# A change to a kernel

A Trainium2 kernel in Tile for eight cores. Each change is traced through the code before it is run; then its result is given, and at the end why.

## The inputs

From the reference program:

~~~python
D_MODEL = 1024
BATCH = 1
SEQ = 1024
DEPTH = 1
DEC_BATCH = 1
DEC_SEQ = 2048
PAST_LEN = 128
D_MIX = 2 * D_MODEL
D_FOURIER = D_MIX // 4
N_FGROUPS = 8
F_GROUP = D_FOURIER // N_FGROUPS
D_SSM = D_MIX - D_FOURIER
HEAD_DIM = 64
N_HEADS = D_SSM // HEAD_DIM
N_BC_GROUPS = 4
HEADS_PER_GROUP = N_HEADS // N_BC_GROUPS
D_STATE = 128
D_CONV = 5
CONV_PAD = D_CONV // 2
CONV_DIM = D_SSM + 2 * N_BC_GROUPS * D_STATE
CHUNK = 128
D_PLE = 256
D_IN_PROJ = 2 * D_FOURIER + D_SSM + CONV_DIM + 2 * N_HEADS
EPS = 1e-6
kernel_name = 'hybrid_fnet_ssd_bidir_encoder'
_drawn_inputs = setup_float32
def setup_float32(seed: int = 0) -> dict:
    key = jax.random.key(0)
    ks = jax.random.split(key, 20)
    nrm = jax.random.normal
    return {
        'x_prompt': nrm(ks[0], (BATCH, SEQ, D_MODEL), jnp.float32),
        'x_sample': nrm(ks[1], (DEC_BATCH, DEC_SEQ, D_MODEL), jnp.float32),
        'p_prompt': nrm(ks[2], (DEPTH, BATCH, SEQ, D_PLE), jnp.float32),
        'p_sample': nrm(ks[3], (DEPTH, DEC_BATCH, DEC_SEQ, D_PLE), jnp.float32),
        'norm_w': 1.0 + 0.02 * nrm(ks[4], (DEPTH, D_MODEL), jnp.float32),
        'w_in': nrm(ks[5], (DEPTH, D_MODEL, D_IN_PROJ), jnp.float32) * D_MODEL ** -0.5,
        'w_fmix': nrm(ks[6], (DEPTH, N_FGROUPS, F_GROUP, F_GROUP), jnp.float32) * F_GROUP ** -0.5,
        'conv_w': nrm(ks[7], (DEPTH, D_CONV, CONV_DIM), jnp.float32) * D_CONV ** -0.5,
        'conv_b': 0.02 * nrm(ks[8], (DEPTH, CONV_DIM), jnp.float32),
        'a_log_f': jnp.log(jax.random.uniform(ks[9], (DEPTH, N_HEADS), jnp.float32, 1.0, 16.0)),
        'a_log_b': jnp.log(jax.random.uniform(ks[10], (DEPTH, N_HEADS), jnp.float32, 1.0, 16.0)),
        'dt_bias_f': _dt_bias(ks[11]),
        'dt_bias_b': _dt_bias(ks[12]),
        'd_skip': 1.0 + 0.1 * nrm(ks[13], (DEPTH, N_HEADS), jnp.float32),
        'ssd_norm_w': 1.0 + 0.02 * nrm(ks[14], (DEPTH, D_SSM), jnp.float32),
        'w_out': nrm(ks[15], (DEPTH, D_MIX, D_MODEL), jnp.float32) * D_MIX ** -0.5,
        'w_ple_in': nrm(ks[16], (DEPTH, D_PLE, D_MODEL), jnp.float32) * D_PLE ** -0.5,
        'w_ple_gate': nrm(ks[17], (DEPTH, D_MODEL, D_MODEL), jnp.float32) * D_MODEL ** -0.5,
        'final_norm_w': 1.0 + 0.02 * nrm(ks[18], (D_MODEL,), jnp.float32),
    }
def setup_float32(seed=0):
    import zlib
    import numpy as np
    out = dict(_drawn_inputs(seed))
    spreads = {}
    factors = {'norm_w': 3.143,
     'conv_b': 9.105,
     'ssd_norm_w': 16.015,
     'final_norm_w': 8.399,
     'd_skip': 8.0}
    for name, (base, spread) in spreads.items():
        noise = np.random.default_rng([zlib.crc32(name.encode()), seed]).standard_normal(out[name].shape)
        drawn = base * np.exp(spread * noise) if base else spread * noise
        out[name] = __import__('jax').numpy.asarray(drawn.astype(out[name].dtype))
    for name, factor in factors.items():
        out[name] = (out[name] * factor).astype(out[name].dtype)
    return out
def setup_inputs():
    return {k: jnp.asarray(v).astype(jnp.bfloat16) for k, v in setup_float32(0).items()}
~~~

## The kernel

This version passes the check below. Parts that the changes do not touch are left out, as marked.

~~~python
import numpy as np
import ml_dtypes
import concourse.bass as bass
import concourse.tile as tile
from concourse import mybir
BF = mybir.dt.bfloat16
F32 = mybir.dt.float32
ACTF = mybir.ActivationFunctionType
ALU = mybir.AluOpType
PSUM = bass.MemoryType.PSUM
EPS = 1e-6
ALLC = [list(range(8))]
def input_shard_spec():
    return {}
def _consts(nc):
# ... lines 16 to 19 left out
    masks = nc.inline_tensor(m.astype(bf), name="c_masks")
# ... lines 21 to 33 left out
    return masks, dft, dftp, chan
def kernel(tc, ins, outs):
    nc = tc.nc
    V, S, G, T = nc.vector, nc.scalar, nc.gpsimd, nc.tensor
# ... lines 38 to 42 left out
    es = ExitStack()
    with es:
        const = es.enter_context(tc.sbuf_pool(name="const", bufs=1))
        ov = es.enter_context(tc.sbuf_pool(name="ov", bufs=1))
        work = es.enter_context(tc.sbuf_pool(name="work", bufs=2))
        psA = es.enter_context(tc.psum_pool(name="psA", bufs=2))
        psB = es.enter_context(tc.psum_pool(name="psB", bufs=2))
        psC = es.enter_context(tc.psum_pool(name="psC", bufs=2))
        psD = es.enter_context(tc.psum_pool(name="psD", bufs=2))
        KB = 1024
        W = ov.tile([128, 8, 774], BF, name="W", offset=56 * KB)
        win = ins["w_in"]
        xTs = {}
        def load_xT(o, b):
            xT = ov.tile([128, 8, 512], BF, name="xT", bufs=2, offset=69 * KB)
            nc.sync.dma_start_transpose(out=xT[:], in_=o.x[0, b * 512:(b + 1) * 512, :])
            xTs[o.q, b] = xT
        xtoks = {}
        def load_xtok(o, b, eng=None):
            for i in range(4):
                xt = xtoks[o.q, b, i] = const.tile([128, 1024], BF, name="xtok", bufs=4)
                (eng or nc.sync).dma_start(out=xt[:], in_=o.x[0, b * 512 + i * 128:b * 512 + (i + 1) * 128, :])
        def wseg(eng, o, n, src):
            eng.dma_start(out=W[:, :, o:o + n],
                          in_=win[0, :, bass.ds(src, n)].rearrange("(k p) n -> p k n", p=128))
        class Q:
            pass
        qs = []
        for q, (xn, pn, N, si) in enumerate(seqs):
            o = Q()
            o.x, o.p, o.N, o.nch, o.nb, o.q = ins[xn], ins[pn], N, N // 128, N // 512, q
            qs.append(o)
        P, M = qs
        normw = const.tile([128, 8], BF, name="normw")
        normwf = const.tile([128, 8], F32, name="normwf")
        masks = const.tile([128, 6, 128], BF, name="masks")
        U, LO, SUF, PRE, ID, ONE = [masks[:, i, :] for i in range(6)]
        nh = const.tile([128, 4], F32, name="nh")
        def wscale(lo, hi):
            for k in range(8):
                V.tensor_scalar(W[:, k, lo:hi], W[:, k, lo:hi], normwf[:, k:k + 1], None, ALU.mult)
        def load_start():
            load_xT(M, 0)
            nc.scalar.dma_start(out=normw[:], in_=ins["norm_w"][0, :].rearrange("(k p) -> p k", p=128),
                                allow_slow_non_contiguous=True)
            load_xtok(M, 0, nc.scalar)
            wseg(nc.scalar, 0, 128, 2560 + 192 * pid)
            nc.scalar.dma_start(out=masks[:], in_=c_masks[:])
            wseg(nc.sync, 128, 64, 2560 + 128 + 192 * pid)
            wseg(nc.sync, 192, 64, 512 + 64 * pid)
            wseg(nc.sync, 256, 128, 4096 + 128 * grp)
            wseg(nc.sync, 384, 128, 4608 + 128 * grp)
            wseg(nc.sync, 512, 192, 1024 + 192 * pid)
            wseg(nc.sync, 704, 64, 64 * pid)
            wseg(nc.sync, 768, 3, 5120 + 3 * pid)
            wseg(nc.sync, 771, 3, 5144 + 3 * pid)
            V.tensor_copy(normwf[:], normw[:])
            G.memset(nh[:], -0.5)
            wscale(0, 128)
            wscale(128, 256)
            wscale(256, 384)
            wscale(384, 512)
            wscale(512, 774)
        dtb = Aneg = dsk = cwT = cbr = diag = Gm = None
        def setup2():
            nonlocal dtb, Aneg, dsk, cwT, cbr, diag
            cwr = const.tile([5, 448], BF, name="cwr")
            cw = ins["conv_w"]
            cb = ins["conv_b"]
            csegs = [(0, 192, 192 * pid), (192, 128, 1536 + 128 * grp), (320, 128, 2048 + 128 * grp)]
            cbr = const.tile([1, 448], BF, name="cbr")
            for o, n, src in csegs:
                G.dma_start(out=cwr[:, o:o + n], in_=cw[0, :, bass.ds(src, n)])
                G.dma_start(out=cbr[:, o:o + n], in_=cb[0:1, bass.ds(src, n)])
            cwT = const.tile([128, 4, 6], F32, name="cwT")
            diag = const.tile([128, 4, 5, 128], BF, name="diag")
            for i, (o, n) in enumerate([(0, 128), (128, 64), (192, 128), (320, 128)]):
                pt = psB.tile([128, 2, 8], BF, tag="b", name="pt_cw")
                T.transpose(pt[0:n, 0, 0:5], cwr[:, o:o + n], masks[0:5, 4, 0:5])
                T.transpose(pt[0:n, 1, 0:1], cbr[:, o:o + n], masks[0:1, 4, 0:1])
                V.tensor_copy(cwT[0:n, i, 0:5], pt[0:n, 0, 0:5])
                V.tensor_copy(cwT[0:n, i, 5:6], pt[0:n, 1, 0:1])
                for k in range(5):
                    G.tensor_scalar(diag[0:n, i, k, 0:n], masks[0:n, 4, 0:n], cwT[0:n, i, k:k + 1], None, ALU.mult)
            hv = const.tile([128, 15], BF, name="hv")
            for i, nm in enumerate(["dt_bias_f", "dt_bias_b", "a_log_f", "a_log_b", "d_skip"]):
                G.dma_start(out=hv[:, 3 * i:3 * i + 3],
                            in_=ins[nm][0:1, bass.ds(3 * pid, 3)].partition_broadcast(128))
            dtb = const.tile([128, 6], F32, name="dtb")
            V.tensor_copy(dtb[:], hv[:, 0:6])
            Aneg = const.tile([128, 6], F32, name="Aneg")
            S.activation(Aneg[:], hv[:, 6:12], ACTF.Exp)
            V.tensor_scalar(Aneg[:], Aneg[:], -1.0, None, ALU.mult)
            dsk = const.tile([128, 3], F32, name="dsk")
            V.tensor_copy(dsk[:], hv[:, 12:15])
        def setup3():
            nonlocal Gm
            wf = const.tile([64, 64], BF, name="wf")
            G.dma_start(out=wf[:], in_=ins["w_fmix"][0, bass.ds(pid, 1), :, :].rearrange("o c d -> (o c) d"))
            chan = const.tile([64, 128], BF, name="chan")
            G.dma_start(out=chan[:], in_=c_chan[:])
            pg = psB.tile([128, 128], F32, tag="b", name="pg")
            T.matmul(pg[64:128, 0:64], chan[:, 0:64], wf[:], start=True, stop=True)
            T.matmul(pg[64:128, 64:128], chan[:, 64:128], wf[:], start=True, stop=True)
            Gm = const.tile([128, 2, 4, 256], BF, name="Gm")
            lay = [[(0, 1), (0, 1), (1, 1), (1, 1)], [(0, 1), (1, 1), (1, 1), (0, -1)],
                   [(0, 1), (0, -1), (1, 1), (1, -1)], [(0, 1), (1, -1), (1, 1), (0, 1)]]
            for q, N in enumerate((1024, 2048)):
                for c in range(4):
                    for i, (w, sg) in enumerate(lay[c]):
                        S.mul(Gm[64:128, q, c, 64 * i:64 * i + 64], pg[64:128, 64 * w:64 * w + 64],
                                        float(sg) / float(np.sqrt(N)))
        dft = ov.tile([128, 4, 4, 2, 512], BF, name="dft", offset=0)
        dftp = const.tile([128, 4, 2, 2, 256], BF, name="dftp")
        wple = const.tile([128, 2, 1024], BF, name="wple")
        ssw = const.tile([128, 16], BF, name="ssw")
        fnw = const.tile([128, 1024], BF, name="fnw")
        L = {}
        def load_dft():
            for c in range(4):
                nc.sync.dma_start(out=dft[:, c], in_=c_dft[:, c])
            nc.sync.dma_start(out=dftp[:], in_=c_dftp[:])
        def load_small():
            G.memset(ssw[:], 1.0)
            snv = ins["ssd_norm_w"][0, :].rearrange("(r f) -> f r", f=192)
            sswv = ssw[:].rearrange("p (r two) -> p r two", two=2)
            nc.sync.dma_start(out=sswv[:, :, 0], in_=snv[0:128, :], allow_slow_non_contiguous=True)
            nc.sync.dma_start(out=sswv[0:64, :, 1], in_=snv[128:192, :], allow_slow_non_contiguous=True)
            nc.sync.dma_start(out=wple[:], in_=ins["w_ple_in"][0].rearrange("(k p) n -> p k n", p=128))
            nc.sync.dma_start(out=fnw[:], in_=ins["final_norm_w"][:].unsqueeze(0).partition_broadcast(128))
        def load_wout():
            wout = L["wout"] = ov.tile([128, 16, 1024], BF, name="wout", offset=0)
            wo = ins["w_out"]
            for r in range(8):
                b = 512 + 192 * r
                nc.sync.dma_start(out=wout[:, 2 * r, :], in_=wo[0, b:b + 128, :])
                nc.sync.dma_start(out=wout[0:64, 2 * r + 1, :], in_=wo[0, b + 128:b + 192, :])
                nc.sync.dma_start(out=wout[64:128, 2 * r + 1, :], in_=wo[0, 64 * r:64 * r + 64, :])
        def load_wgate():
            wgate = L["wgate"] = ov.tile([128, 8, 1024], BF, name="wgate", offset=32 * KB)
            nc.sync.dma_start(out=wgate[:], in_=ins["w_ple_gate"][0].rearrange("(k p) n -> p k n", p=128))
        for o in qs:
            q, N = o.q, o.N
            off = 32 * KB
            def big(shape, dt, name, nbytes):
                nonlocal off
                if q == 0:
                    return const.tile(shape, dt, name=name)
                t = ov.tile(shape, dt, name=name, offset=off)
                off += nbytes
                return t
            o.C = big([128, N], BF, f"C{q}", 2 * N)
            o.u = big([128, N + 4], BF, f"u{q}", 2 * N + 64)
            o.sz = big([128, o.nch, 256], BF, f"sz{q}", 512 * o.nch)
            o.Sb = big([128, o.nch, 192], BF, f"Sb{q}", 384 * o.nch)
            V.memset(o.u[:, 0:2], 0.0)
            V.memset(o.u[:, N + 2:N + 4], 0.0)
            o.dt = const.tile([128, o.nch, 6], F32, name=f"dt{q}")
            o.a = const.tile([128, o.nch, 6], BF, name=f"a{q}")
            o.ey = const.tile([128, o.nch, 6], F32, name=f"ey{q}")
            o.dec = const.tile([128, o.nch, 6], F32, name=f"dec{q}")
# ... lines 204 to 232 stand in the diff
                S.copy(dst, src)
            pend.clear()
        def in_proj(o, b):
            rstd, rrow = o.rs[b]
            xT = xTs[o.q, b]
            pr = o.pr[b] = const.tile([128, 3, 516], BF, name="projr", bufs=3)
            if b == 0:
                V.memset(pr[:, :, 0:2], 0.0)
            else:
                G.tensor_copy(pr[:, :, 0:2], o.pr[b - 1][:, :, 512:514])
            if b == o.nb - 1:
                V.memset(pr[:, :, 514:516], 0.0)
            for t in range(4):
                pp = psA.tile([128, 512], F32, tag="a", name="pp")
                for k in range(8):
# ... lines 248 to 255 stand in the diff
                for k in range(8):
                    T.matmul(pp[:], xT[:, k, i * 128:(i + 1) * 128], W[:, k, 512:774], start=(k == 0), stop=(k == 7))
# ... lines 258 to 267 stand in the diff
                pc = psB.tile([128, 512], F32, tag="b", name="pc")
                for k in range(5):
                    T.matmul(pc[:], diag[:, 2 + t, k, :], pr[:, 1 + t, k:k + 512],
                             start=(k == 0), stop=(k == 4))
                if t == 0:
                    o.B[b] = work.tile([128, 512], BF, name="Bc")
                    dst = o.B[b][:]
# ... lines 275 to 280 stand in the diff
                pc = psB.tile([128, 192], F32, tag="b", name="pcx")
                T.matmul(pc[:], masks[0:1, 5, :], cbr[:, 0:192], start=True, stop=False, skip_group_check=True)
                for k in range(5):
                    T.matmul(pc[:, 0:128], pr[:, 0, i * 128 + k:i * 128 + k + 128], diag[:, 0, k, :],
                             start=False, stop=(k == 4), skip_group_check=True)
                for k in range(5):
# ... lines 287 to 293 stand in the diff
                hs = slice(3 * d, 3 * d + 3)
                T.matmul(pd[:, 0, :, hs], m_in, o.a[:, cs, hs], start=True, stop=True, skip_group_check=True)
                T.matmul(pd[:, 1, :, hs], m_ex, o.a[:, cs, hs], start=True, stop=True, skip_group_check=True)
            T.matmul(pd[:, 2], ONE, o.a[:, cs, :], start=True, stop=True, skip_group_check=True)
            S.activation(o.ey[:, cs, :], pd[:, 0], ACTF.Exp)
            S.activation(o.dec[:, cs, :], pd[:, 2], ACTF.Exp)
            wgt = work.tile([128, 4, 2, 6], BF, name="wgt")
            S.activation(wgt[:, :, 1, :], pd[:, 1], ACTF.Exp)
            V.tensor_tensor(wgt[:, :, 1, :], wgt[:, :, 1, :], o.dt[:, cs, :], ALU.mult)
            V.tensor_copy(wgt[:, :, 0, :], o.dt[:, cs, :])
            pb = psB.tile([128, 4, 128], BF, tag="b", name="pb")
            for i in range(4):
                c = b * 4 + i
                T.transpose(pb[:, i, :], o.B[b][:, i * 128:(i + 1) * 128], ID)
            Bt = work.tile([128, 4, 128], BF, name="Bt")
            S.copy(Bt[:], pb[:])
            pcb = psC.tile([128, 4, 128], F32, tag="c", name="pcb")
            for i in range(4):
                c = b * 4 + i
                T.matmul(pcb[:, i, :], o.B[b][:, i * 128:(i + 1) * 128], o.C[:, c * 128:(c + 1) * 128],
                         start=True, stop=True)
            cbm = work.tile([128, 4, 2, 128], BF, name="cbm")
            V.tensor_tensor(cbm[:], pcb[:].unsqueeze(2).to_broadcast([128, 4, 2, 128]),
                            masks[:, 0:2, :].unsqueeze(1).to_broadcast([128, 4, 2, 128]), ALU.mult)
# ... lines 318 to 333 stand in the diff
                V.tensor_tensor(GG[:], E[:].unsqueeze(1).to_broadcast([128, 2, 3, 128]),
                                cbm[:, i].unsqueeze(2).to_broadcast([128, 2, 3, 128]), ALU.mult)
                XX = work.tile([128, 2, 6, 64], BF, name="XX")
                xsv = o.xs[b][:, i, :].rearrange("p (h d) -> p h d", h=3)
                V.tensor_tensor(XX[:].rearrange("p v (d h) e -> p (v d) h e", d=2),
                                xsv.unsqueeze(1).to_broadcast([128, 4, 3, 64]),
                                wgt[:, i].rearrange("p v (d h) -> p (v d) h", d=2).unsqueeze(3).to_broadcast([128, 4, 3, 64]),
# ... lines 341 to 349 stand in the diff
                    for d in range(2):
                        T.matmul(py[:, 64 * h:64 * h + 64], GG[:, d, h, :], XX[:, 0, 3 * d + h, :],
                                 start=False, stop=(d == 1), skip_group_check=True)
                yd = o.ysend[:, c, 0:192]
                if c == 0:
# ... lines 355 to 362 stand in the diff
                if c < o.nch - 1:
                    for h in range(3):
                        hs = slice(64 * h, 64 * h + 64)
                        V.scalar_tensor_tensor(o.hf[:, hs], o.hf[:, hs], o.dec[:, c, h:h + 1], pS[:, hs],
                                               ALU.mult, ALU.add)
                    o.Hf = work.tile([128, 192], BF, name="Hf")
# ... lines 369 to 385 stand in the diff
            for c in range(4):
                for kh in range(nkt // 2):
                    pz = psB.tile([128, 2, 256], F32, tag="b", name="pz")
                    for kt in range(2):
                        s0 = 2 + c + 512 * (2 * kh + kt)
                        T.matmul(pz[:, kt], o.u[64:128, s0:s0 + 509:4], Gm[64:128, o.q, c, :], start=True, stop=True)
                    if (c + kh) % 2:
                        S.copy(Z[:, c, 2 * kh:2 * kh + 2, :], pz[:])
                    else:
                        V.tensor_copy(Z[:, c, 2 * kh:2 * kh + 2, :], pz[:])
        def fourierK(o):
            nkt = o.N // 512
            Z = o.Z
            tab = dft if nkt == 4 else dftp
            for j in range(nkt):
                pf = psB.tile([128, 256], F32, tag="b", name="pf")
                for half in range(2):
                    lst = [(c, kt, s) for c in ((0, 2), (1, 3))[half] for kt in range(nkt) for s in range(2)]
                    for n, (c, kt, s) in enumerate(lst):
                        k0 = 128 * j
                        T.matmul(pf[:, 128 * half:128 * half + 128],
                                 tab[:, c, kt, s, k0:k0 + 128],
                                 Z[:, c, kt, 128 * s:128 * s + 128],
# ... lines 409 to 418 stand in the diff
            if c == o.nch - 1:
                V.tensor_copy(o.hb[:], o.Sb[:, c, :])
            else:
                for h in range(3):
                    hs = slice(64 * h, 64 * h + 64)
                    V.scalar_tensor_tensor(o.hb[:, hs], o.hb[:, hs], o.dec[:, c, 3 + h:4 + h], o.Sb[:, c, hs],
# ... lines 425 to 430 stand in the diff
                hstep(o, hi - 1)
                hstep(o, hi - 2)
            for c in range(hi - 1, lo - 1, -1):
                ys = o.ysend[:, c, 0:192]
                hstep(o, c - 2)
                if c < o.nch - 1:
                    po = psD.tile([128, 3, 64], F32, tag="d", name="po")
                    T.matmul(po[:].rearrange("p h d -> p (h d)"), o.C[:, c * 128:(c + 1) * 128],
                             o.Hb.pop(c)[:], start=True, stop=True)
                    t = work.tile([128, 3, 64], BF, name="tb")
# ... lines 441 to 446 stand in the diff
                S.activation(sqs[:], o.ysend[:, c, 0:192], ACTF.Square,
                             accum_out=o.ysend[:, c, 256:258].bitcast(F32))
        def a2a(o, half, rnd):
            if rnd == 1:
                Y = work.tile([128, 8, 258], BF, name="Y", bufs=1)
            else:
                Y = ov.tile([128, 8, 258], BF, name="YA", offset=64 * KB)
            with tc.collective(replica_groups=ALLC, shared_outs=[Y[:]], sems=1) as cc:
                (recv,) = cc.sems
                inc = cc.remote_dma_broadcast_einops(Y[:].bitcast(mybir.dt.int32), o.ysend[:, 8 * half:8 * half + 8, :].bitcast(mybir.dt.int32), remote_sem=recv,
                                                     rearrange="R p S f -> S p R f")
                cc.wait_inc(recv, 16, acquire=[Y[:]])
            return Y
        def body(late, o, half, Y):
            wout, wgate = L["wout"], L["wgate"]
            xr = ov.tile([128, 1024], BF, name="xr", offset=83 * KB)
            row = (8 * half + pid) * 128
            nc.sync.dma_start(out=xr[:], in_=o.x[0, bass.ds(row, 128), :])
            pr = late.tile([128, 256], BF, name="pr", bufs=1)
            nc.sync.dma_start(out=pr[:], in_=o.p[0, 0, bass.ds(row, 128), :])
            sv = Y[:, :, 256:258].bitcast(F32).rearrange("p (g t) o -> p g (t o)", t=2)
            gs = late.tile([128, 4], F32, name="gs")
            V.tensor_tensor(gs[:], sv[:, :, 0], sv[:, :, 1], ALU.add)
            V.tensor_scalar(gs[:], gs[:], 1.0 / 384, EPS, ALU.mult, ALU.add)
# ... lines 471 to 476 stand in the diff
                for i in range(4):
                    kk = q4 * 4 + i
# ... lines 479 to 484 stand in the diff
                T.transpose(pt[:, i, :], pr[:, 128 * i:128 * i + 128], ID)
            S.copy(pT[:], pt[:])
            h = ov.tile([128, 1024], F32, name="h", offset=73 * KB)
            hb = ov.tile([128, 1024], BF, name="hbf", tag="hbf", offset=79 * KB)
            for n in range(2):
                ns = slice(512 * n, 512 * n + 512)
                ph = psA.tile([128, 512], F32, tag="a", name="ph")
                for k in range(16):
# ... lines 493 to 498 stand in the diff
                for i in range(4):
# ... lines 500 to 505 stand in the diff
                pg2 = psA.tile([128, 512], F32, tag="a", name="pg2")
                for k in range(8):
                    T.matmul(pg2[:], hT[:, k, :], wgate[:, k, ns], start=(k == 0), stop=(k == 7))
                gt = ov.tile([128, 512], F32, name="gt", offset=81 * KB)
                S.activation(gt[:], pg2[:], ACTF.Tanh, scale=0.5)
                pl = psC.tile([128, 512], F32, tag="c", name="pl")
                for k in range(2):
                    T.matmul(pl[:], pT[:, k, :], wple[:, k, ns], start=(k == 0), stop=(k == 1))
# ... lines 514 to 526 stand in the diff
                (recv,) = cc.sems
                cc.remote_dma_broadcast_einops(og_t[:], om[:], remote_sem=recv, repeat="R p f -> S p R f")
# ... lines 529 to 591 stand in the diff
~~~

## The check

Each version is built for the chip and then run in the instruction-level simulator with its race detector on. The run must end, and the outputs must be finite and agree with the reference within bounds. A version can fail by a data race, a semaphore race, a deadlock, NaN or inf, wrong values, a read of memory that it has not written, or a refusal by the build. The simulator fills memory that was never written with NaN and refuses most reads of bytes that still belong to an earlier tile. Tile gives a tile its slot at its first write; tiles of one tag take their slots in the order in which the code first writes them, while other ready work may be reordered; a deadlock over slots is found when the kernel is built.

## Change 1, to the kernel above

~~~diff
--- before.py
+++ after.py
@@ -204,29 +204,34 @@
             o.hf = const.tile([128, 192], F32, name=f"hf{q}")
             o.hb = const.tile([128, 192], F32, name=f"hb{q}")
             o.ysend = const.tile([128, o.nch, 258], BF, name=f"ys{q}")
-            o.B, o.xs, o.pr, o.rs = {}, {}, {}, {}
+            o.B, o.xs, o.pr, o.rs, o.R = {}, {}, {}, {}, {}
         def sq1(o, b, i):
             if i == 0:
                 o.rs[b] = work.tile([128, 4], F32, name="ss", bufs=3)
             xt = xtoks.pop((o.q, b, i))
             S.activation(xt[:], xt[:], ACTF.Square, accum_out=o.rs[b][:, i:i + 1])
-        def rfin(o, b):
+        def rfin_a(o, b):
             ss = o.rs[b]
             rstd = work.tile([128, 4], F32, name="rstd", bufs=4)
             V.tensor_scalar(rstd[:], ss[:], 1.0 / 1024, EPS, ALU.mult, ALU.add)
             G.tensor_tensor(rstd[:], rstd[:], nh[:, 0:4], ALU.pow)
+            rb = work.tile([128, 4, 128], BF, name="rb", bufs=1)
+            for i in range(4):
+                V.tensor_scalar(rb[:, i, :], ONE, rstd[:, i:i + 1], None, ALU.mult)
+            o.rs[b] = (rstd, rb)
+        def rfin_b(o, b):
+            rstd, rb = o.rs[b]
             rp = psC.tile([128, 512], F32, tag="c", name="rp")
             for i in range(4):
-                rb = work.tile([128, 128], BF, name="rb")
-                V.tensor_scalar(rb[:], ONE, rstd[:, i:i + 1], None, ALU.mult)
-                T.matmul(rp[:, i * 128:(i + 1) * 128], rb[:], ID, start=True, stop=True)
-            rrow = const.tile([128, 512], F32, name="rrow", bufs=3)
+                T.matmul(rp[:, i * 128:(i + 1) * 128], rb[:, i, :], ID, start=True, stop=True)
+            rrow = const.tile([128, 512], F32, name="rrow", bufs=2)
             S.copy(rrow[:], rp[:])
             o.rs[b] = (rstd, rrow)
         def stats(o, b):
             for i in range(4):
                 sq1(o, b, i)
-            rfin(o, b)
+            rfin_a(o, b)
+            rfin_b(o, b)
         pend = []
         def flush():
             for dst, src in pend:
@@ -248,8 +253,9 @@
                     T.matmul(pp[:], W[:, k, t * 128:(t + 1) * 128], xT[:, k, :], start=(k == 0), stop=(k == 7))
                 dst = o.u[:, 2 + b * 512:2 + (b + 1) * 512] if t == 1 else pr[:, max(0, t - 1), 2:514]
                 V.tensor_tensor(dst, pp[:], rrow[:], ALU.mult)
-            if b > 0:
-                G.tensor_copy(o.pr[b - 1][:, :, 514:516], pr[:, :, 2:4])
+                if t == 3 and b > 0:
+                    G.tensor_copy(o.pr[b - 1][:, :, 514:516], pr[:, :, 2:4])
+                yield 1
             for i in range(4):
                 c = b * 4 + i
                 pp = psA.tile([128, 262], F32, tag="a", name="ppt")
@@ -258,10 +264,12 @@
                 S.activation(o.sz[:, c, :], pp[:, 0:256], ACTF.Silu, scale=rstd[:, i:i + 1])
                 flush()
                 V.scalar_tensor_tensor(o.dt[:, c, :], pp[:, 256:262], rstd[:, i:i + 1], dtb[:], ALU.mult, ALU.add)
+                yield 1
             cs = slice(b * 4, b * 4 + 4)
             S.activation(o.dt[:, cs, :], o.dt[:, cs, :], ACTF.Softplus)
             V.tensor_tensor(o.a[:, cs, :], o.dt[:, cs, :],
                             Aneg[:].unsqueeze(1).to_broadcast([128, 4, 6]), ALU.mult)
+            yield 1
         def conv(o, b):
             pr = o.pr[b]
             for t in range(2):
@@ -275,6 +283,7 @@
                 else:
                     dst = o.C[:, b * 512:(b + 1) * 512]
                 S.activation(dst, pc[:], ACTF.Silu, bias=cwT[:, 2 + t, 5:6])
+                yield 1
             o.xs[b] = work.tile([128, 4, 192], BF, name="xs")
             for i in range(4):
                 c = b * 4 + i
@@ -287,7 +296,13 @@
                     T.matmul(pc[:, 128:192], o.u[0:64, c * 128 + k:c * 128 + k + 128], diag[0:64, 1, k, 0:64],
                              start=False, stop=(k == 4), skip_group_check=True)
                 S.activation(o.xs[b][:, i, :], pc[:], ACTF.Silu)
-        def intra(o, b, nxt=None):
+                yield 1
+        def mkR(o, c):
+            R = o.R[c] = work.tile([128, 2, 3, 128], BF, name="R", bufs=3)
+            for d, m in enumerate((U, LO)):
+                G.tensor_tensor(R[:, d], m.unsqueeze(1).to_broadcast([128, 3, 128]),
+                                o.a[:, c, 3 * d:3 * d + 3].unsqueeze(2).to_broadcast([128, 3, 128]), ALU.mult)
+        def intra(o, b, nxt=None, fill=None):
             cs = slice(b * 4, b * 4 + 4)
             pd = psC.tile([128, 3, 4, 6], F32, tag="c", name="pd")
             for d, (m_in, m_ex) in enumerate([(U, SUF), (LO, PRE)]):
@@ -318,16 +333,13 @@
             Es = {}
             def expo(i):
                 c = b * 4 + i
-                R = work.tile([128, 2, 3, 128], BF, name="R")
-                for d, m in enumerate((U, LO)):
-                    G.tensor_tensor(R[:, d], m.unsqueeze(1).to_broadcast([128, 3, 128]),
-                                    o.a[:, c, 3 * d:3 * d + 3].unsqueeze(2).to_broadcast([128, 3, 128]), ALU.mult)
+                R = o.R.pop(c)
                 pse = psC.tile([128, 3, 128], F32, tag="c", name="pse")
                 T.matmul(pse[:], SUF, R[:, 0], start=True, stop=False)
                 T.matmul(pse[:], PRE, R[:, 1], start=False, stop=True)
                 E = Es[i] = work.tile([128, 3, 128], BF, name="E", bufs=3)
                 S.activation(E[:], pse[:], ACTF.Exp)
-            def chunk(i):
+            def chunk_a(i):
                 c = b * 4 + i
                 E = Es[i]
                 GG = work.tile([128, 2, 3, 128], BF, name="GG")
@@ -341,9 +353,15 @@
                                 ALU.mult)
                 xsD = work.tile([128, 3, 64], BF, name="xsD")
                 G.tensor_tensor(xsD[:], xsv, dsk[:].unsqueeze(2).to_broadcast([128, 3, 64]), ALU.mult)
+                return GG, XX, xsD
+            def chunk_b(i, GG, XX, xsD):
+                c = b * 4 + i
                 pS = psD.tile([128, 384], F32, tag="d", name="pS")
                 T.matmul(pS[:], Bt[:, i, :], XX[:, 1].rearrange("p h d -> p (h d)"), start=True, stop=True)
                 pend.append((o.Sb[:, c, :], pS[:, 192:384]))
+                if c > 0:
+                    po = psC.tile([128, 3, 64], F32, tag="c", name="pof")
+                    T.matmul(po[:].rearrange("p h d -> p (h d)"), o.C[:, c * 128:(c + 1) * 128], o.Hf[:], start=True, stop=True)
                 py = psD.tile([128, 192], F32, tag="d", name="py")
                 T.matmul(py[:], ID, xsD[:].rearrange("p h d -> p (h d)"), start=True, stop=False, skip_group_check=True)
                 for h in range(3):
@@ -355,8 +373,6 @@
                     V.memset(o.hf[:], 0.0)
                     S.copy(yd, py[:])
                 else:
-                    po = psC.tile([128, 3, 64], F32, tag="c", name="pof")
-                    T.matmul(po[:].rearrange("p h d -> p (h d)"), o.C[:, c * 128:(c + 1) * 128], o.Hf[:], start=True, stop=True)
                     t = work.tile([128, 3, 64], BF, name="tf")
                     V.tensor_tensor(t[:], po[:], o.ey[:, c, 0:3].unsqueeze(2).to_broadcast([128, 3, 64]), ALU.mult)
                     V.tensor_tensor(yd, py[:], t[:].rearrange("p h d -> p (h d)"), ALU.add)
@@ -369,17 +385,22 @@
                     V.tensor_copy(o.Hf[:], o.hf[:])
             expo(0)
             for i in range(4):
+                if b * 4 + i + 2 < o.nch:
+                    mkR(o, b * 4 + i + 2)
                 if i < 3:
                     expo(i + 1)
                     flush()
-                chunk(i)
-                if nxt and i == 0:
-                    sq1(*nxt, 0)
-                    sq1(*nxt, 1)
-                if nxt and i in (1, 2):
-                    sq1(*nxt, i + 1)
-                if nxt and i == 2:
-                    rfin(*nxt)
+                t3 = chunk_a(i)
+                if fill:
+                    fill(i)
+                chunk_b(i, *t3)
+                if nxt and i < 2:
+                    sq1(*nxt, 2 * i)
+                    sq1(*nxt, 2 * i + 1)
+                if nxt and i == 1:
+                    rfin_a(*nxt)
+            if nxt:
+                rfin_b(*nxt)
         def fourierZ(o):
             nkt = o.N // 512
             Z = o.Z = const.tile([128, 4, nkt, 256], BF, name="Z", tag="Z")
@@ -409,10 +430,11 @@
                                  start=(n == 0), stop=(n == len(lst) - 1), skip_group_check=True)
                 ri = work.tile([128, 128], F32, name="ri")
                 S.copy(ri[:], pf[:, 128:256])
-                yy = work.tile([128, 4, 64], F32, name="yy")
+                yy = work.tile([128, 4, 64], F32, name="yy", bufs=1)
                 V.tensor_tensor(yy[:, 0:2].rearrange("p a b -> p (a b)"), pf[:, 0:128], ri[:], ALU.add)
                 V.tensor_tensor(yy[:, 2:4].rearrange("p a b -> p (a b)"), pf[:, 0:128], ri[:], ALU.subtract)
                 V.tensor_tensor(o.ysend[:, j::nkt, 192:256], yy[:], o.sz[:, j::nkt, 192:256], ALU.mult)
+                yield 1
         def hstep(o, c):
             if c <= 0:
                 return
@@ -425,6 +447,10 @@
                                            ALU.mult, ALU.add)
             o.Hb[c - 1] = work.tile([128, 192], BF, name="Hb", bufs=4)
             G.tensor_copy(o.Hb[c - 1][:], o.hb[:])
+        def run(g, n=1000):
+            for _ in range(n):
+                if next(g, None) is None:
+                    break
         def outputs(o, hi, lo):
             if hi == o.nch:
                 o.Hb = {}
@@ -441,6 +467,7 @@
                     V.tensor_tensor(t[:], po[:], o.ey[:, c, 3:6].unsqueeze(2).to_broadcast([128, 3, 64]), ALU.mult)
                     V.tensor_tensor(ys, ys, t[:].rearrange("p h d -> p (h d)"), ALU.add)
                 G.tensor_tensor(ys, ys, o.sz[:, c, 0:192], ALU.mult)
+                yield 1
         def sumsq(o, half):
             for c in range(8 * half, 8 * half + 8):
                 sqs = work.tile([128, 192], BF, name="sqs")
@@ -471,6 +498,7 @@
             G.tensor_tensor(gs[:], gs[:], nh[:, 0:4], ALU.pow)
             for r in range(8):
                 V.tensor_scalar(Y[:, r, 0:192], Y[:, r, 0:192], gs[:, r // 2:r // 2 + 1], None, ALU.mult)
+            yield 1
             YT = ov.tile([128, 16, 128], BF, name="YT", offset=69 * KB)
             for q4 in range(4):
                 pt = psB.tile([128, 4, 128], BF, tag="b", name="ptY")
@@ -479,6 +507,8 @@
                     T.transpose(pt[:, i, :], Y[:, kk // 2, 128 * (kk % 2):128 * (kk % 2) + 128], ID)
                 V.tensor_tensor(YT[:, q4 * 4:q4 * 4 + 4, :], pt[:],
                                 ssw[:, q4 * 4:q4 * 4 + 4].unsqueeze(2).to_broadcast([128, 4, 128]), ALU.mult)
+                if q4 % 2:
+                    yield 1
             pT = late.tile([128, 2, 128], BF, name="pT", bufs=1)
             pt = psB.tile([128, 2, 128], BF, tag="b", name="ptP")
             for i in range(2):
@@ -493,6 +523,7 @@
                     T.matmul(ph[:], YT[:, k, :], wout[:, k, ns], start=(k == 0), stop=(k == 15))
                 V.tensor_tensor(h[:, ns], ph[:], xr[:, ns], ALU.add)
                 S.copy(hb[:, ns], h[:, ns])
+                yield 1
             hT = ov.tile([128, 8, 128], BF, name="hT", offset=77 * KB)
             for q4 in range(2):
                 pt = psB.tile([128, 4, 128], BF, tag="b", name="ptH")
@@ -500,6 +531,7 @@
                     kk = q4 * 4 + i
                     T.transpose(pt[:, i, :], hb[:, 128 * kk:128 * kk + 128], ID)
                 S.copy(hT[:, q4 * 4:q4 * 4 + 4, :], pt[:])
+            yield 1
             s2 = late.tile([128, 2], F32, name="s2")
             for n in range(2):
                 ns = slice(512 * n, 512 * n + 512)
@@ -514,13 +546,14 @@
                 V.scalar_tensor_tensor(gt[:], gt[:], 1.0, pl[:], ALU.add, ALU.mult)
                 V.scalar_tensor_tensor(h[:, ns], gt[:], 0.5, h[:, ns], ALU.mult, ALU.add)
                 S.activation(gt[:], h[:, ns], ACTF.Square, accum_out=s2[:, n:n + 1])
+                yield 1
             rs = late.tile([128, 1], F32, name="rs")
             V.tensor_tensor(rs[:], s2[:, 0:1], s2[:, 1:2], ALU.add)
             V.tensor_scalar(rs[:], rs[:], 1.0 / 1024, EPS, ALU.mult, ALU.add)
             G.tensor_tensor(rs[:], rs[:], nh[:, 0:1], ALU.pow)
             om = ov.tile([128, 1024], BF, name="hbf", tag="hbf", offset=79 * KB)
             V.scalar_tensor_tensor(om[:], h[:], rs[:, 0:1], fnw[:], ALU.mult, ALU.mult)
-            return om
+            bcast(o, half, om)
         def bcast(o, half, om):
             og_t = ov.tile([128, 8, 1024], BF, name="og", offset=48 * KB)
             with tc.collective(replica_groups=ALLC, shared_outs=[og_t[:]], sems=1) as cc:
@@ -529,63 +562,98 @@
                 cc.wait_inc(recv, 16, acquire=[og_t[:]])
             ovw = outs[o.q][0, 1024 * half:1024 * half + 1024, :].rearrange("(r p) f -> p r f", p=128)
             nc.sync.dma_start(out=ovw, in_=og_t[:])
+        def mix(*gens):
+            tot = max(n for _, n in gens)
+            done = [0] * len(gens)
+            for k in range(1, tot + 1):
+                for x, (g, n) in enumerate(gens):
+                    want = (k * n + tot - 1) // tot
+                    run(g, want - done[x])
+                    done[x] = want
+            for g, n in gens:
+                run(g)
         late = work
-        with tc.manual_schedule(engines={mybir.EngineType.Activation, mybir.EngineType.SP}):
+        with tc.manual_schedule(engines={mybir.EngineType.Activation, mybir.EngineType.SP, mybir.EngineType.PE}):
             load_start()
             stats(M, 0)
             load_xT(M, 1)
             load_xtok(M, 1)
+            ip = in_proj(M, 0)
+            run(ip, 4)
             setup2()
-            stats(M, 1)
-            in_proj(M, 0)
+            for i in range(4):
+                sq1(M, 1, i)
+            rfin_a(M, 1)
+            run(ip)
+            rfin_b(M, 1)
             load_xT(M, 2)
             load_xtok(M, 2)
-            stats(M, 2)
+            ip = in_proj(M, 1)
+            run(ip, 4)
+            for i in range(4):
+                sq1(M, 2, i)
+            rfin_a(M, 2)
             load_xtok(M, 3)
             load_dft()
-            in_proj(M, 1)
+            mkR(M, 0)
+            mkR(M, 1)
+            run(ip)
             load_xT(M, 3)
-            conv(M, 0)
-            intra(M, 0, (M, 3))
+            rfin_b(M, 2)
+            run(conv(M, 0))
+            ip = in_proj(M, 2)
+            intra(M, 0, (M, 3), lambda i: run(ip, 1))
             load_xtok(P, 0)
             load_small()
-            in_proj(M, 2)
+            run(ip)
             load_xT(P, 0)
-            conv(M, 1)
-            intra(M, 1, (P, 0))
+            run(conv(M, 1))
+            ip = in_proj(M, 3)
+            intra(M, 1, (P, 0), lambda i: run(ip, 1))
+            load_xtok(P, 1)
+            run(ip)
+            load_xT(P, 1)
             setup3()
-            load_xtok(P, 1)
-            in_proj(M, 3)
-            load_xT(P, 1)
-            conv(M, 2)
-            intra(M, 2, (P, 1))
-            in_proj(P, 0)
-            conv(M, 3)
+            run(conv(M, 2))
+            ip = in_proj(P, 0)
+            intra(M, 2, (P, 1), lambda i: run(ip, 1))
+            run(ip)
             fourierZ(M)
-            intra(M, 3)
-            fourierK(M)
+            run(conv(M, 3))
+            ip = in_proj(P, 1)
+            intra(M, 3, None, lambda i: run(ip, 1))
+            flush()
+            mkR(P, 0)
+            mkR(P, 1)
+            fk = fourierK(M)
+            mix((outputs(M, 16, 12), 4), (fk, 4))
             load_wout()
-            in_proj(P, 1)
-            outputs(M, 16, 8)
-            conv(P, 0)
+            mix((outputs(M, 12, 8), 4), (ip, 5))
+            mix((outputs(M, 8, 4), 4), (conv(P, 0), 6))
             sumsq(M, 1)
             Y0 = a2a(M, 1, 0)
-            outputs(M, 8, 0)
+            fourierZ(P)
+            mix((outputs(M, 4, 0), 4), (conv(P, 1), 6))
             load_wgate()
-            conv(P, 1)
-            fourierZ(P)
             sumsq(M, 0)
             Y1 = a2a(M, 0, 1)
-            intra(P, 0)
-            om = body(late, M, 1, Y0)
-            bcast(M, 1, om)
-            intra(P, 1)
+            g0 = body(late, M, 1, Y0)
+            intra(P, 0, None, lambda i: run(g0, 1 if i else 0))
+            run(g0, 2)
+            intra(P, 1, None, lambda i: run(g0, 1))
             flush()
-            fourierK(P)
-        outputs(P, 8, 0)
-        sumsq(P, 0)
-        om = body(late, M, 0, Y1)
-        bcast(M, 0, om)
-        Y2 = a2a(P, 0, 2)
-        om = body(late, P, 0, Y2)
-        bcast(P, 0, om)
+            run(g0)
+            g1 = body(late, M, 0, Y1)
+            fk = fourierK(P)
+            ob = outputs(P, 8, 0)
+            run(ob, 1)
+            run(fk, 1)
+            run(ob, 1)
+            run(fk)
+            for _ in range(6):
+                run(ob, 1)
+                run(g1, 1)
+            sumsq(P, 0)
+            Y2 = a2a(P, 0, 2)
+            run(g1)
+            run(body(late, P, 0, Y2))
~~~

### Trace

1. The diff in order.
 - Stats: `rfin` becomes `rfin_a` (rstd, one `rb` [128,4,128], bufs=1) and `rfin_b` (psC `rp`, `rrow` bufs 3 to 2).
 - `in_proj`: generator, four yields over `t`, four over `i`, one at the end. The edge copy moves into `t == 3`.
 - `conv`: generator, six yields.
 - `mkR`: R is built ahead, bufs=3, kept in `o.R`.
 - `chunk` is split into `chunk_a` and `chunk_b`. `pof` (tag c) is taken before `py` (tag d).
 - `intra` loop: `mkR(c+2)`, `fill(i)` between the halves, `sq1` at i<2, `rfin_a` at i=1, `rfin_b` after the loop.
 - `fourierK`, `outputs`, `body`: generators. `yy` gets bufs=1, and `body` now calls `bcast` itself.
 - `mix` and a reordered main program. `mybir.EngineType.PE` joins Activation and SP in `manual_schedule`.

2. `rb`, one slot. `rfin_a(M,1)` follows `rfin_b(M,0)` inside `stats`. `rfin_a(M,2)` follows `rfin_b(M,1)`. `rfin_a(M,3)` sits in `intra(M,0)`, after `rfin_b(M,2)`. Each reader is emitted before the next writer, so this closes.

3. `rrow`, two slots. Is a row still needed at the third allocation? `rfin_b(M,2)` comes after `run(ip)` has finished `in_proj(M,1)`, so row M0 is free. `rfin_b(M,3)` needs row M1's slot, also finished, while `in_proj(M,2)` holds row M2. Two suffice.

4. R, three slots. `mkR(M,0)` and `mkR(M,1)` precede `run(ip)`. Could the first read `o.a` unwritten? `o.a[:, 0:4]` was written at the end of `in_proj(M,0)`, already drained. In `intra(M,0)`, i=2 calls `mkR(4)`, whose `o.a` comes from the drained `in_proj(M,1)`. At b=3, i=2 gives c+2=16, which the guard skips. P gets its own `mkR(P,0)` and `mkR(P,1)`. R(c) is popped by `expo` one trip before chunk c, so at most three live.

5. Overlaid offsets in `ov`. `wout` (0 to 32 KiB) covers `dft`, and `load_wout` follows the mix that drains `fk`. `wgate` (32 to 48 KiB) covers C1, u1 and sz1, whose last readers `outputs(M, 4, 0)` are drained first. `YA` (64 KiB, 4128 bytes) covers the end of W, and `in_proj(P,1)` is drained in `mix((outputs(M, 12, 8), 4), (ip, 5))` before `a2a(M, 1, 0)`. `Y2` reuses `YA` after `run(g0)`. These close.

6. PSUM tags a, b and c. `pp`, `pc`, `pz`, `pf`, `pt`, `ph` and `pg2` are each consumed before the next yield. `pse` is consumed within `expo`. `pof` is taken before `py` but read in the same `chunk_b`, and no other tag-c tile lies between. No deferred reader exists on these tags.

7. Tag d, two slots: in `intra`, `pS` and `py`. `pS` has a deferred reader, `pend.append((o.Sb[:, c, :], pS[:, 192:384]))`, copied by `S.copy(dst, src)` only inside `flush()`. By hand through `intra(M,0)`, slots A and B:
 - i=0: `expo(1)`, flush, then pS0 in A and py0 in B; pend=[pS0].
 - i=1: `expo(2)`, flush copies pS0, then pS1 and py1; pend=[pS1].
 - i=2: `expo(3)`, flush copies pS1, then pS2 and py2; pend=[pS2].
 - i=3: `if i < 3` is false, so neither `expo` nor `flush` runs. pend is still [pS2] at `chunk_b(3)`.

8. Could `fill(3)` flush? `ip = in_proj(M, 2)` is fresh, and each `fill` runs one yield. fill(0) to fill(3) are t=0..3, which end at `yield 1` inside the `t` loop. The `flush()` in `in_proj` stands in the later `i` loop, reached only at `run(ip)` after `intra`. So no flush occurs.

9. Then `chunk_b(3)`: pS3 takes the slot that py2 leaves after its vector add. py3 needs another: one slot holds pS2, the other pS3, and both wait for ScalarE copies in the next flush. Three live tiles, two slots. With TensorE in the manual order, the `py` matmul must come before everything TensorE is given later.

10. What does ScalarE do before that flush? In order: `rfin_b(M,3)` with `S.copy(rrow[:], rp[:])`, then in `run(ip)` `S.activation(o.sz[:, c, :], ...)`, then `flush()`. `rp` comes from `T.matmul(rp[:, ...], rb[:, i, :], ID, ...)`, emitted after py3 on TensorE. The chain: py3 waits for the copy of pS2; that copy stands behind the `rrow` copy on ScalarE; the `rrow` copy waits for the `rp` matmul; that matmul stands behind py3 on TensorE. This is a cycle.

11. Why did the earlier version not meet it? It had the same missing flush at i=3, but `manual_schedule` held only Activation and SP. TensorE's ready `in_proj` matmuls could go ahead of py3, letting ScalarE reach the flush. `rfin` also ran at i=2, before chunk 3. The change withdraws the first freedom and places `rfin_b` after chunk 3. Even without `rfin_b`, the first `sz` activation needs a `ppt` matmul behind py3.

12. Could the Sb copy move earlier on ScalarE? Activation is in the manual set too, so its written order stands. The left-out lines do not reach here: `flush`, the loop and both chunk halves are printed in full. The definition of `manual_schedule` is not printed; its name and arguments say the listed engines keep the written order.

13. Forecast. Data ordering, slot reuse in SBUF and first writes hold in the places traced. The tag-d cycle is met already in the first `intra` call and does not depend on timing, only on the listed engines keeping written order. It should show as a slot deadlock when the kernel is built, ahead of any numerical result.

Verdict before the run: it deadlocks (chance of passing: 22 in 100).

### Result

The version deadlocked.

~~~text
concourse.bass_interp.DeadlockException: Deadlock detected!
Tile R_1068 (needed by I-1069, InstTensorTensor from kernel.py::303) is waiting for a slot of tag 'R' (without tag= or offset=, a tile's tag is its name) of pool 'work' (bufs=3); all of that tag's slots are held by R_1018, R_764, R_809.
Tile py_833 (needed by I-834, InstMatmult from kernel.py::366) is waiting for a slot of tag 'd' of pool 'psD' (bufs=2); all of that tag's slots are held by pS_789, pS_829.
Tile xT_917 (needed by I-918, InstDmaTransposeAnt from kernel.py::58) is waiting for a slot of tag 'offset=70656 bytes=8192 bufs=2 align_bytes=32' of pool 'ov' (bufs=2); all of that tag's slots are held by xT_424, xT_555.
Tile projr_1426 (needed by I-1427, InstMemset from kernel.py::245) is waiting for a slot of tag 'projr' (without tag= or offset=, a tile's tag is its name) of pool 'const' (bufs=3); all of that tag's slots are held by projr_1032, projr_434, projr_677.
If the tiles on a line above must be live at the same time, raise bufs= for their tag or give some of them another tag.
If tiles on the same bytes must be live at the same time, give one of them other bytes, for example with offset= or a larger ring window.
Core 0, ins I-835, InstMatmult from kernel.py::369 deadlocked waiting for instruction I-834, InstMatmult from kernel.py::366 to start in instruction I-835
Core 0, ins I-836, InstMatmult from kernel.py::369 deadlocked waiting for instruction I-835, InstMatmult from kernel.py::369 to start in instruction I-836
Core 0, ins I-836, InstMatmult from kernel.py::369 deadlocked waiting for instruction I-834, InstMatmult from kernel.py::366 to start in instruction I-836
Core 0, ins I-837, InstMatmult from kernel.py::369 deadlocked waiting for instruction I-836, InstMatmult from kernel.py::369 to start in instruction I-837
Core 0, ins I-839, InstMatmult from kernel.py::369 deadlocked waiting for instruction I-838, InstMatmult from kernels/tile_own_8
~~~

## Trying a fix

Step 9 found this fault: py_833, needed by I-834, is py3; the tag-d slots are held by pS_789 (pS2) and pS_829 (pS3). The repair tried here puts pS2's ScalarE copy before `chunk_b(3)`; `flush()` outside `if i < 3` does that in every `intra` call.

~~~diff
--- before.py
+++ after.py
@@ -390,5 +390,5 @@
                 if i < 3:
                     expo(i + 1)
-                    flush()
+                flush()
                 t3 = chunk_a(i)
                 if fill:
~~~

At i=3 the copy of pS2 now waits only for a matmul already ahead on TensorE, so pS3 and py3 fit the two slots. At most pS3 stays pending, until `run(ip)`, an explicit `flush()` or the next trip. The R, xT and projr waits look like consequences, since their readers stand behind py3. No buffer grows. The remaining risk is a second fault in the generator order or in left-out lines. Chance of passing: 85 in 100.

The patched version passed the check.

The run confirms that the tag-d cycle is gone and that no second fault stood behind it for the check; it does not test the `mix` order or the overlays singly, and the patched version was not run on a chip. The patch cures the fault and gives up only the deferral of pS2's copy past chunk 3. The forecast's "now waits only for a matmul already ahead" is too narrow: the copy also stands behind `expo(3)`'s Exp on ScalarE.

## Why change 1 failed

Where the engines involved keep their written order, a deferred reader that frees a slot must not wait, itself or through earlier work on its own engine, for anything written behind the access that waits for that slot. That the listed engines keep written order is inferred from the call and borne out by the runs; the slot rule is the message's and the check's. Before the change, TensorE's freedom to be reordered, with `rfin` at i=2, protected the conditional flush.

On a chip. The build stops while the instructions are being ordered, so no program exists and nothing reaches a chip.

The trace in hindsight. The forecast was right, and steps 7 to 10 decided it. The tile numbers place the stop in the first `intra`: `py_833` lies between `projr_677` and `projr_1032`, likely `in_proj(M, 2)` and `in_proj(M, 3)`.

Step 5 is false in "C1, u1 and sz1, whose last readers `outputs(M, 4, 0)`": `outputs` reads C and sz, never u. The last printed reader of u1 is `conv(M, 3)`, which runs earlier, so the overlay conclusion stands.

The first build stopped too early to settle steps 2 to 6; the patched version's pass agrees with their conclusions but tests none of them alone.

To carry over. When an engine is added to a manually ordered set, count the live tiles of each tag on every loop trip, the last one included, with the tiles whose reader sits in a deferred list, and check that the releasing instruction does not depend on work written after the waiting one.
